# A change to a kernel

A Trainium2 kernel in raw Bass. Each change is traced through the code before it is run; then its result is given, and at the end why.

## The inputs

From the reference program:

~~~python
D_MODEL = 1024
BATCH = 1
SEQ = 256
DEPTH = 2
N_EVEN = (DEPTH + 1) // 2
N_ODD = DEPTH // 2
D_FF = 2816
N_MOD = 9
EPS = 1e-6
ATT_HEADS = 4
ATT_QK_DIM = 64
ATT_V_DIM = 2 * ATT_QK_DIM
QK_COLS = ATT_HEADS * 2 * ATT_QK_DIM
ATT_WIDTH = ATT_HEADS * ATT_V_DIM
Q_BLOCK = 128
POOL_WINDOWS = (2, 4, 8, 16)
POOL_GROUPS = len(POOL_WINDOWS)
POOL_WIDTH = D_MODEL // 2
POOL_GROUP_DIM = POOL_WIDTH // POOL_GROUPS
AB_IN_WIDTH = 2 * QK_COLS + ATT_WIDTH + POOL_WIDTH
MIX_WIDTH = ATT_WIDTH + POOL_WIDTH
CONV_WIDTH = D_MODEL
CONV_K = 3
DN_HEADS = 4
DN_HEAD_DIM = 128
DN_KEY_DIM = DN_HEADS * DN_HEAD_DIM
DN_VAL_DIM = DN_HEADS * DN_HEAD_DIM
DN_CONV = 4
DN_CHUNK = 64
CV_CHANNELS = 512
CV_KERNEL = 31
MLA_HEADS = 4
MLA_Q_LORA = 384
MLA_KV_LORA = 256
MLA_NOPE = 128
MLA_ROPE = 64
MLA_V = 128
ATTN_BLOCK = 128
ROPE_THETA = 10000.0
N_BRANCHES = 3
DEEPNORM_ALPHA = (2 * DEPTH) ** 0.25
DEEPNORM_BETA = (8 * DEPTH) ** -0.25
NORM_EPS = 1e-5
D_IN = sum(IN_SIZES)
def setup_inputs(seed=0):
    out = dict(first_inputs(seed))
    for name, value in second_inputs(seed + 1).items():
        if name != "x":
            out[name + "_2"] = value
    return out
def setup_inputs(seed=0):
    import zlib
    import numpy as np
    out = dict(_drawn_inputs(seed))
    spreads = {}
    factors = {'qk_norm_g': 3.956,
     'lambda_q1': 8.0,
     'lambda_q2': 2.885,
     'subln_g': 2.708,
     'b_gate_2': 8.0,
     'dn_a_log_2': 4.011,
     'dn_dt_bias_2': 3.927,
     'dn_norm_w_2': 8.0,
     'cv_glu_b_2': 8.0,
     'cv_dw_b_2': 8.0,
     'cv_ln_g_2': 8.0,
     'cv_ln_b_2': 8.0,
     'cv_b_pw2_2': 8.0,
     'mla_q_norm_w_2': 8.0,
     'mla_w_uq_2': 2.761,
     'mla_kv_norm_w_2': 8.0}
    for name, (base, spread) in spreads.items():
        noise = np.random.default_rng([zlib.crc32(name.encode()), seed]).standard_normal(out[name].shape)
        drawn = base * np.exp(spread * noise) if base else spread * noise
        out[name] = jnp.asarray(drawn.astype(out[name].dtype))
    for name, factor in factors.items():
        out[name] = (out[name] * factor).astype(out[name].dtype)
    return out
~~~

## The kernel

This version passes the check below. Parts that the changes do not touch are left out, as marked.

~~~python
import math
from contextlib import ExitStack
import concourse.bass as bass
from concourse import mybir
F32 = mybir.dt.float32
F32R = mybir.dt.float32r
BF16 = mybir.dt.bfloat16
I32 = mybir.dt.int32
ALU = mybir.AluOpType
ACT = mybir.ActivationFunctionType
AX = mybir.AxisListType.X
ds = bass.ds
P = 128
T = 256
TT = T // P
D = 1024
KT = D // P
DFF = 2816
PAIRS = DFF // 256
# ... lines 20 to 40 left out
ADA_SLOTS = 6
# ... lines 42 to 45 left out
GATES = 3
MIX_MEM = 12288
def block_kernel(nc, a, out):
    keep = ExitStack()
    with keep:
        def sb(name, shape, dt=F32):
            return keep.enter_context(nc.sbuf_tensor(name, shape, dt))
        def sem(name):
            return keep.enter_context(nc.semaphore(name))
# ... lines 55 to 89 left out
        mix_mem = sb("mix_mem", [P, MIX_MEM])
# ... lines 91 to 110 left out
        class Carve:
            def __init__(self, start=0):
                self.at = start
            def __call__(self, *shape, parts=P):
                n = math.prod(shape)
                assert self.at + n <= MIX_MEM
# ... lines 117 to 119 left out
        ada_acc = carve(6, D)
        gate_row = carve(GATES, D)
        ada_raw = [flat(spare), flat(probs), flat(out_sb)] + [gate_row[:, i, :] for i in range(GATES)]
# ... lines 123 to 127 left out
        a_cols = carve(85)
        b_cols = carve(2, 72)
        c_act = carve(KT)
        mod = carve(18, KT)
        norm_col = carve(6, KT)
# ... lines 133 to 145 left out
        assert carve.at <= 6 * D
# ... lines 147 to 149 left out
        xn = shaped(flat(diag), (TT, D))
        gain_shift = shaped(flat(diag), (2, D))
        x_work = shaped(flat(work), (TT, D))
# ... lines 153 to 192 left out
        ps = keep.enter_context(nc.psum_tensor("ps", [P, 8, 512], F32))
        landed = [sem(f"landed{i}") for i in range(RING)]
        hi_ready = sem("hi_ready")
        lo_ready = sem("lo_ready")
# ... lines 197 to 202 stand in the diff
        gate_in = sem("gate_in")
        gate_mm = sem("gate_mm")
        gate_added = sem("gate_added")
        params_in = sem("params_in")
# ... lines 207 to 210 left out
        const_ready = sem("const_ready")
# ... lines 212 to 214 left out
        c_ready = sem("c_ready")
# ... lines 216 to 317 left out
        class Place:
# ... lines 319 to 321 left out
            def count(self, back=0):
                return 3 * self.turns + (self.n - back)
            def slot(self):
                return self.n % RING
            def turn(self):
                return self.turns + self.n // RING
        def bc(ap, shape):
# ... lines 329 to 335 stand in the diff
            return [j for j in range(width) if (m0 + j) % 3 != 2]
        def gate_blocks(grp):
            m0, width = GROUPS[grp][0:2]
            return [j for j in range(width) if (m0 + j) % 3 == 2]
        def ordered_blocks(grp):
            return gate_blocks(grp) + col_blocks(grp)
# ... lines 342 to 349 stand in the diff
            return 7 + 3 * l + j
        def call_n(l, j):
            return 6 + 3 * l + j
# ... lines 353 to 373 left out
        def _(sp):
            at = Place()
            def slot_free(wait):
                if wait and at.n >= RING:
                    sp.wait_ge(lo_ready, at.count(RING - 1))
                return at.slot()
            def load(src, kt, wait=True):
                s = slot_free(wait)
                n = src.shape[-1]
                dst = raw[s][:, 0:kt * n].rearrange("p (k n) -> p k n", k=kt)
                if kt > 1:
                    sp.dma_start(dst[:, kt // 2:kt, :], src[:, kt // 2:kt, :]).then_inc(landed[s], 16)
                    sp.dma_start(dst[:, 0:kt // 2, :], src[:, 0:kt // 2, :]).then_inc(landed[s], 16)
                else:
                    sp.dma_start(dst[:, :, 0:n // 2], src[:, :, 0:n // 2]).then_inc(landed[s], 16)
                    sp.dma_start(dst[:, :, n // 2:n], src[:, :, n // 2:n]).then_inc(landed[s], 16)
                at.n += 1
            def load_gu(wg, wu, start, half, wait=True):
                s = slot_free(wait)
                dst = raw[s][:].rearrange("p (k n) -> p k n", k=4)
                ks = slice(4 * half, 4 * half + 4)
                sp.dma_start(dst[:, :, 0:256], cols_of(wg, start)[:, ks, :]).then_inc(landed[s], 16)
                sp.dma_start(dst[:, :, 256:512], cols_of(wu, start)[:, ks, :]).then_inc(landed[s], 16)
                at.n += 1
            def cols_of(w, start, n=256):
                return w.rearrange("(k p) n -> p k n", p=P)[:, :, start:start + n] if isinstance(start, int) \
                    else w.rearrange("(k p) n -> p k n", p=P)[:, :, ds(start, n)]
            def rows_of(w, i):
                return w.rearrange("(f k p) n -> p f k n", p=P, k=2)[:, i, :, :] if isinstance(i, int) \
                    else w.rearrange("(f k p) n -> p (f k) n", p=P, k=2)[:, ds(i * 2, 2), :]
# ... lines 404 to 410 stand in the diff
                    load_gu(wg, wu, i * 256 + 256, 0)
                    load_gu(wg, wu, i * 256 + 256, 1)
                    load(rows_of(wd, i), 2)
# ... lines 414 to 417 left out
                with sp.Fori(1, PAIRS - 2) as i:
# ... lines 419 to 423 left out
                sp.wait_ge(x_lo_ready, at_half(c, 1, 1))
                src = rows_of(wd, PAIRS - 1)
                dst = raw_d.rearrange("p (k n) -> p k n", k=2)
                sp.dma_start(dst[:, 0:1, :], src[:, 0:1, :]).then_inc(d_landed, 16)
                sp.dma_start(dst[:, 1:2, :], src[:, 1:2, :]).then_inc(d_landed, 16)
# ... lines 429 to 431 left out
            def ln_gains(l, j):
                for i, part in enumerate("gb"):
                    sp.dma_start(gain_shift[:, i, :], bc(a[f"ln{j + 1}_{part}_2"][ds(l, 1), :], (P, D)))\
# ... lines 435 to 444 left out
            def mix_a1():
                w = a["w_in_c"][0]
                for part in (1, 2, 0):
                    load(cols_of(w, part * D), KT)
                base = at.turns
                with sp.Fori(0, 3) as j:
                    at.turns = base + j
                    for part in (1, 2, 0):
                        load(cols_of(w, j * 256 + (part * D + 256)), KT)
# ... lines 454 to 458 left out
            def load_kr_ab(w):
                s = slot_free(True)
                dst = raw[s][:, 0:KT * KR_AB].rearrange("p (k n) -> p k n", k=KT)
                sp.dma_start(dst[:, :, 0:64], cols_of(w, C_KR, 64)).then_inc(landed[s], 16)
                sp.dma_start(dst[:, :, 64:KR_AB], cols_of(w, C_AB, 8)).then_inc(landed[s], 16)
                at.n += 1
            def lay(name, l):
                w = a[name]
                return w[ds(l, 1)].rearrange("o k n -> (o k) n")
            for t in range(TT):
                sp.dma_start(xt[:, t, :], a["x"][0, t * P:(t + 1) * P, :]).then_inc(x_in, 16)
# ... lines 470 to 474 left out
            for lo_, hi_, src in rows:
                sp.dma_start(a_rows[lo_:hi_, :], src).then_inc(params_in, 16)
            sp.dma_start(b_rows[:, :, :], a["b_ada"].rearrange("l (r p) -> r l p", p=P)).then_inc(params_in, 16)
            def ffn_a(l, i, c, late=False):
                ffn_start(a["ffn_wg"][l, i], a["ffn_wu"][l, i], late)
# ... lines 480 to 486 left out
            assert at.n == A_CHUNKS
            ffn_start(a["ffn1_w_gate_2"][0], a["ffn1_w_up_2"][0])
            with sp.Fori(0, 2) as l:
# ... lines 490 to 502 left out
                for b, name in enumerate(("dn_w_o_2", "cv_w_pw2_2", "mla_w_o_2")):
                    for j in range(4):
                        load(cols_of(w_in, C_GATE + D * b + 256 * j), KT)
                    for j in range(2):
                        load(cols_of(lay(name, l), 512 * j, 512), 4)
                sp.wait_ge(hd_rows, call_h(l, 3) + 1)
# ... lines 509 to 516 left out
                assert at.n == B0 + B_LAYER_CH + EARLY
            for t in range(TT):
                sp.wait_ge(h_ready, at_half(border_b(1, 2), t, 1))
                sp.dma_start(out[0, t * P:(t + 1) * P, :], xt[:, t, :]).then_inc(stored, 16)
            sp.wait_ge(stored, 16 * TT)
        @block.gpsimd
        def _(pool):
            g = nc.gpsimd
# ... lines 525 to 535 stand in the diff
                g.tensor_tensor(rstd[:, 0:n], moment[:, 0:n], half_neg[:, 0:n], ALU.pow).then_inc(done, 1)
            def norm_power(n):
                for t in range(TT):
# ... lines 539 to 544 stand in the diff
            g.memset(half_sel[:], 1.0)
            g.memset(quads[:], 0.0)
            g.iota(count_i[:], pattern=[[1, T]], base=1, channel_multiplier=0)
            pool.drain()
            select(ident[:], ALU.not_equal, 1.0, 0, [[-1, P]], 1)
# ... lines 550 to 565 stand in the diff
                    pool.dma_start(qk_gain[64 * half:64 * half + 64, j:j + 1],
                                   a["qk_norm_g"][0, j, :].rearrange("(p o) -> p o", o=1)).then_inc(params2_in, 16)
            for j, name in enumerate(("lambda_q1", "lambda_k1", "lambda_q2", "lambda_k2")):
                pool.dma_start(lam_in[:, j:j + 1], a[name].rearrange("o p -> p o")).then_inc(params2_in, 16)
            pool.dma_start(pool_w[:, :, :], a["pool_w"].rearrange("o g c d -> c (o g) d")).then_inc(params2_in, 16)
            def head_power(call, n):
                power(call, n, hd_moment, hd_rstd)
            def gate_bias(n, l, m):
                pool.dma_start(gate_row[:, n % GATES, :], bc(a["b_ada"][l:l + 1, D * m:D * m + D], (P, D)))\
                    .then_inc(gate_in, 16)
# ... lines 576 to 581 stand in the diff
                        pool.wait_ge(x_new, 2 * (n - GATES) + 2)
                    gate_bias(n, *divmod(m0 + j, 9))
# ... lines 584 to 590 stand in the diff
                    half = width // 2
                    src = u_in if n == 0 else win[(n + 1) % 2]
                    dst = win[n % 2]
                    g.tensor_tensor(dst[:, n:4, half:T], src[:, n:4, half:T], src[:, n:4, 0:T - half], ALU.add)
                    g.tensor_copy(dst[:, n:4, 0:half], src[:, n:4, 0:half])
# ... lines 596 to 619 left out
            for s in range(LEVELS):
# ... lines 621 to 631 left out
                g.tensor_tensor(levels[:], levels[:], level_tmp, ALU.add)
# ... lines 633 to 648 left out
            def vec(name, l):
                w = a[name]
                return w[ds(l, 1), :].rearrange("o (r p) -> (o r) p", p=P)
            with pool.Fori(0, 2) as l:
# ... lines 653 to 658 left out
                pool.dma_start(rows2[:, :], a["dn_conv_w_2"][ds(l, 1)].rearrange("o j (t p) -> (o j t) p", p=P))\
                    .then_inc(lay_rows, 16)
                pool.dma_start(rows3[:, :], a["cv_dw_w_2"][ds(l, 1)].rearrange("o j (t p) -> (o j t) p", p=P))\
                    .then_inc(lay_rows, 16)
                pool.dma_start(head_par[:, 0, :], bc(a["dn_a_log_2"][ds(l, 1), :], (P, 4))).then_inc(lay_small, 16)
                pool.dma_start(head_par[:, 1, :], bc(a["dn_dt_bias_2"][ds(l, 1), :], (P, 4))).then_inc(lay_small, 16)
# ... lines 665 to 667 left out
                for sh in range(TAPS):
# ... lines 669 to 671 left out
                    for t in (2, 3):
                        wcol = cols3[:, 4 * j + t:4 * j + t + 1]
                        if sh == 0:
                            g.tensor_tensor(conv[:, t, :], glu[:, t, :], bc(wcol, (P, T)), ALU.mult)
                            pool.drain()
                            g.tensor_scalar(conv[:, t, :], conv[:, t, :], cols1[:, CB_DW + t:CB_DW + t + 1], None, ALU.add)
# ... lines 678 to 680 left out
                    if sh:
                        for t in (2, 3):
                            g.tensor_tensor(conv[:, t, sh:T], conv[:, t, sh:T], ptmp[:, t - 2, 0:T - sh], ALU.add)
# ... lines 684 to 686 left out
                pool.dma_start(uq[:, :, :], a["mla_w_uq_2"][ds(l, 1)].rearrange("o (k p) n -> p (o k) n", p=P))\
                    .then_inc(mla_w, 16)
                pool.dma_start(ukv[:, :, :], a["mla_w_ukv_2"][ds(l, 1)].rearrange("o (k p) n -> p (o k) n", p=P))\
# ... lines 690 to 695 left out
        def _(pe):
            at = Place()
            def take(j=0):
                pe.wait_ge(lo_ready, at.count(-j) + 1)
# ... lines 700 to 703 left out
            def split_mm(dst, wh, wl, vh, vl, start, stop_):
                pe.matmul(dst, wh, vh, start=start, stop=False, skip_group_check=True)
                pe.matmul(dst, wh, vl, start=False, stop=False, skip_group_check=True)
                return pe.matmul(dst, wl, vh, start=False, stop=stop_, skip_group_check=True)
            def cols_chunk(bank, vh, vl, kt=KT, n=256, waits=None, order=None, first=0):
# ... lines 709 to 712 left out
                for m in range(n // P):
                    dst = ps[:, bank + m // 2, T * (m % 2):T * (m % 2) + T]
                    for i, k in enumerate(order):
                        if m == 0 and waits is not None:
                            waits(i)
                        last = split_mm(dst, h[:, k, m * P:m * P + P], lw[:, k, m * P:m * P + P],
                                        vh[:, first + k, :], vl[:, first + k, :], i == 0, i == kt - 1)
# ... lines 720 to 722 left out
            def turn_x(c, t, src):
                for half in range(2):
                    pe.wait_ge(h_ready, at_half(c, t, half))
                    for i in range(4):
                        k = 4 * half + i
                        last = pe.transpose(ps[:, 4 + 2 * t + half, i * P:i * P + P], src[:, t, k * P:k * P + P], ident[:])
                    last.then_inc(xt_done, 1)
# ... lines 730 to 738 left out
            def to_model(h, lw, vh, vl, t, first, final):
                n = len(vh)
                for k in range(n):
                    for b in range(2):
                        cols = slice(512 * b, 512 * b + 512)
                        last = split_mm(ps[:, 4 + 2 * t + b, :], vh[k], vl[k], h[:, k, cols], lw[:, k, cols],
                                        first and k == 0, final and k == n - 1)
                return last
            def rows_in(s, k=2):
                return (w_hi[s][:, 0:k * D].rearrange("p (k n) -> p k n", k=k),
                        w_lo[s][:, 0:k * D].rearrange("p (k n) -> p k n", k=k))
            def down(h, lw, t, first=False, final=False):
                return to_model(h, lw, [hid_hi[:, t, k, :] for k in range(2)], [hid_lo[:, t, k, :] for k in range(2)],
                                t, first, final)
# ... lines 753 to 758 left out
            def gate_sum(grp, n):
                j = gate_blocks(grp)[n // 2]
                if n == 0:
                    pe.wait_ge(ada_used, GROUPS[grp][2] + KT * len(gate_blocks(grp)))
# ... lines 763 to 773 left out
            def ffn(f, c, src, src_next, grp=None, params=None):
                def made(i, t):
                    pe.wait_ge(hid_made, f * (2 * PAIRS) + (i * 2 + (t + 1)))
                def gates(n):
                    if grp is not None and n < 2 * len(gate_blocks(grp)):
                        gate_sum(grp, n)
                def pair(i, first=False, with_gates=False):
# ... lines 781 to 795 left out
                    down(*rows_in(s), 0, first)
                    used(down(*rows_in(s), 1, first))
                    if with_gates:
                        gates(2)
# ... lines 800 to 809 stand in the diff
                used(gate_up(s1, 1, 1))
                pair(1, True)
                base = at.turns
                alike = PAIRS - 1 if grp is None else PAIRS - 2
# ... lines 814 to 819 left out
                if grp is not None:
# ... lines 821 to 838 left out
                if grp is not None and col_blocks(grp):
# ... lines 840 to 848 left out
                turn_x(c + 1, 0, src_next)
                pe.wait_ge(hid_lo_ready, f * 12 + (n + 2))
                down(*dw, 1, final=True).then_inc(acc_ready, 1)
            def out_rows(s, ks, t, first=False, final=False):
                xs = slice(t * P, t * P + P)
                return to_model(*rows_in(s, len(ks)), [y_hi[:, k, xs] for k in ks], [y_lo[:, k, xs] for k in ks],
                                t, first, final)
            def head_sums(tiles, src, bank, ready, value):
                pe.wait_ge(ready, value)
                for i in range(tiles):
                    for t in range(TT):
                        c = i * TT + t
                        last = pe.matmul(ps[:, bank, c:c + 1], src[:, i, t * P:t * P + P], ones[:, 0:1],
# ... lines 862 to 869 left out
            def attention(item0, heads, score, v_tiles):
                def scores(it):
# ... lines 872 to 875 left out
                    for j in range(heads):
                        last = pe.matmul(ps[:, 4 + 2 * (it % 2) + j, P * b:P * b + P], ident_b[:], cmask_b[:],
                                         start=False, stop=True, skip_group_check=True)
                    last.then_inc(at_scores, 1)
                def turn(it):
# ... lines 881 to 894 left out
                for it in range(8):
                    turn(it)
# ... lines 897 to 899 left out
            pe.wait_ge(const_ready, 1)
            pe.wait_ge(const_dve, 1)
            pe.wait_ge(params_in, 6 * 16)
# ... lines 903 to 908 stand in the diff
            def mix_a0():
                for j in range(8):
                    bank = j % 3
# ... lines 912 to 943 left out
                def score(h, b, bank):
                    for j in range(2):
                        part = slice(64 * j, 64 * j + 64)
                        pe.matmul(ps[:, bank + j, 0:P * (b + 1)], qk[part, h, P * b:P * b + P],
                                         qk[part, 4 + h, 0:P * (b + 1)], start=True, stop=False,
                                         skip_group_check=True)
# ... lines 950 to 959 left out
                out_rows(s0, (4, 5), 0, first=True)
# ... lines 961 to 964 left out
                used(out_rows(s0, (4, 5), 1, first=True))
# ... lines 966 to 972 left out
                turn_x(2, 0, xn)
                used(out_rows(s3, (2, 3), 1, final=True))
            def mix_a1():
                def turn(j, first):
                    if not first:
                        pe.wait_ge(c_copied, j)
                    cols_chunk(0, x_hi, x_lo)
                    if not first:
                        pe.wait_ge(cx_read, j)
                    cols_chunk(1, x_hi, x_lo)
                    if not first:
                        pe.wait_ge(y_made, j + 2)
                    cols_chunk(2, x_hi, x_lo)
                turn(0, True)
                base = at.turns
                with pe.Fori(1, 4) as j:
                    at.turns = base + j - 1
                    turn(j, False)
# ... lines 991 to 995 left out
                out_rows(s0, (0, 1), 0, first=True)
                used(out_rows(s0, (0, 1), 1, first=True))
# ... lines 998 to 1006 left out
                turn_x(5, 0, xn)
# ... lines 1008 to 1010 left out
            turn_x(1, 1, xn)
# ... lines 1012 to 1015 left out
            turn_x(4, 1, xn)
# ... lines 1017 to 1019 left out
            assert at.n == A_CHUNKS
            def mix_b(l):
# ... lines 1022 to 1088 left out
                for h in range(2):
                    pe.matmul(ps[:, 2 + h, :], ident[:], emat[:, 4 * h:4 * h + 4, :], start=True, stop=True,
                              skip_group_check=True)
                pe.wait_ge(tok_done, l + 1)
                for h in range(2):
                    for i, cs in half(h):
                        last = pe.matmul(ps[:, 6 + h, cs], emat[:, i, :], ident[:], start=(i % 4 == 0), stop=True,
                                         skip_group_check=True)
                    last.then_inc(d_mm, 1)
                for s in range(1, LEVELS):
# ... lines 1099 to 1108 left out
                    if s + 1 < LEVELS:
                        for h in range(2):
                            parts_ready(h)
                            for i, cs in half(h):
                                last = pe.matmul(ps[:, 6 + h, cs], emat[:, i, :], tmat[:, i, :], start=False, stop=True,
                                                 skip_group_check=True)
                            last.then_inc(d_mm, 1)
                    for h in range(2):
                        if s + 1 == LEVELS:
                            parts_ready(h)
                        for i, cs in half(h):
                            last = pe.matmul(ps[:, 2 + h, cs], tmat[:, i, :], emat[:, i, :], start=False, stop=True,
                                             skip_group_check=True)
# ... lines 1122 to 1175 left out
                for i in range(5):
                    for t in range(TT):
                        c = t if i < 3 else 2 + t
                        last = pe.matmul(ps[:, 3, c:c + 1], work[:, i, t * P:t * P + P], ones[:, 0:1],
                                         start=(i == 0 and t == 0), stop=(i in (2, 4)), skip_group_check=True)
# ... lines 1181 to 1215 left out
                def score(h, b, bank):
                    dst = ps[:, bank, 0:P * (b + 1)]
                    pe.matmul(dst, q_nope[:, h, P * b:P * b + P], k_nope[:, h, 0:P * (b + 1)], start=True, stop=False,
                              skip_group_check=True)
                    pe.matmul(dst, q_rope[:, h, P * b:P * b + P], k_rope[:, 0:P * (b + 1)], start=False, stop=False,
                              skip_group_check=True)
# ... lines 1222 to 1227 left out
                for j in range(2):
                    out_rows(slots[j], (j,), 0, first=j == 0)
# ... lines 1230 to 1233 left out
                for j in range(2):
                    used(out_rows(slots[j], (j,), 1, first=j == 0))
# ... lines 1236 to 1242 left out
                turn_x(border_b(l, 1), 0, xt)
                used(out_rows(slots[4], (6, 7), 1, final=True))
            with pe.Fori(0, 2) as l:
# ... lines 1246 to 1254 left out
                turn_x(border_b(l, 0), 1, xt)
# ... lines 1256 to 1259 left out
        def _(act):
# ... lines 1261 to 1263 left out
            def convert():
                s, n = at.slot(), chunk_cols(at.n)
                act.wait_ge(landed[s], 32 * (at.turn() + 1))
                if at.n >= RING:
                    act.wait_ge(chunk_used, at.count(RING - 1))
                f(w_hi[s][:, 0:n], raw[s][:, 0:n], ACT.Copy).then_inc(hi_ready, 1)
                at.n += 1
            def ahead(n):
                while at.n < min(n, limit[0]):
                    convert()
# ... lines 1274 to 1286 left out
            def modulated(c, t):
                act.wait_ge(mod_ready, mod_group(c) + 1)
                for half in range(2):
                    act.wait_ge(xt_done, at_half(c, t, half))
                    for i in range(4):
                        k = 4 * half + i
                        last = f(x_fm[:, t, k, :], turned_x(t, half)[:, i, :], ACT.Identity,
                                 bias=mod[:, 3 * c, k:k + 1], scale=norm_col[:, c, k:k + 1])
                    last.then_inc(w_ready, 1)
# ... lines 1296 to 1299 left out
            def ffn(f_no, b, back, front=None, back_next=None):
# ... lines 1301 to 1306 left out
                def hid_rounded(count, tiles):
                    act.wait_ge(hid_turned, f_no * 12 + count)
                    t0, n = tiles[0], len(tiles)
# ... lines 1310 to 1317 stand in the diff
                with act.Fori(1, PAIRS - 1) as i:
                    at.turns = base + i - 1
                    convert()
# ... lines 1321 to 1350 left out
            f(c_act[:], a_cols[:, 77:85], ACT.Silu).then_inc(c_ready, 1)
            def exps(it, item0, heads, scale):
# ... lines 1353 to 1356 left out
                for j in range(heads):
                    last = f(probs[:, it % 2, j, 0:n], ps[:, 4 + 2 * (it % 2) + j, 0:n], ACT.Exp,
                             bias=negmax[:, it, j:j + 1], scale=scale, accum_out=sums[:, it, j:j + 1])
# ... lines 1360 to 1374 left out
            def y_round(count0, made, src, pair):
                act.wait_ge(y_made, made)
                f(y_hi[:, 2 * pair:2 * pair + 2, :], src[:, 2 * pair:2 * pair + 2, :], ACT.Copy)\
                    .then_inc(y_hi_ready, 1)
            def mix_a0(b):
                for j in range(8):
                    ahead(b + j + 3)
                    chunk_done(b + j)
                    src = ps[:, j % 3, :].rearrange("p (k n) -> p k n", k=2)
                    if j < 4:
                        f(qk[:, 2 * j:2 * j + 2, :], src, ACT.Copy)
                        f(work[:, 2 * j:2 * j + 2, :], src, ACT.Square).then_inc(evac, 1)
# ... lines 1387 to 1389 left out
                    elif j > 5:
                        f(u_in[:, 2 * (j - 6):2 * (j - 6) + 2, :], src, ACT.Copy).then_inc(evac, 1)
# ... lines 1392 to 1396 left out
                for i in range(4):
                    src = ps[:, 2 + i // 2, T * (i % 2):T * (i % 2) + T]
                    col = a_cols[:, 49 + i:50 + i]
                    f(work[:, 4 + i, :], src, ACT.Copy, scale=col)
                    last = f(y_hi[:, 4 + i, :], src, ACT.Copy, scale=col)
# ... lines 1402 to 1420 left out
            def a_ffn(f_no, c):
                if c < 5:
                    ffn(f_no, A_FFN[f_no], lambda: modulated(c, 1), norm_front(c + 1), lambda: modulated(c + 1, 0))
                else:
                    ffn(f_no, A_FFN[f_no], lambda: modulated(c, 1), None, lambda: rounded_x(c + 1, 0))
            def mixer_end(e, c):
# ... lines 1427 to 1430 left out
                modulated(c, 0)
                ahead(e + 6)
                squared(c, 1)
                normed(c, 1)
            act.wait_ge(x_in, 16 * TT)
            for t in range(TT):
# ... lines 1437 to 1444 stand in the diff
            ahead(A_MIX[0] + 3)
            modulated(1, 1)
            mix_a0(A_MIX[0])
# ... lines 1448 to 1451 left out
            modulated(4, 1)
# ... lines 1453 to 1455 left out
            def mix_b(l):
# ... lines 1457 to 1470 left out
                def gate_out(g):
# ... lines 1472 to 1475 left out
                    for i in range(2):
                        m = 2 * j + i
                        last = f(gate[:, m, :], bank(g)[:, T * i:T * i + T], ACT.Sigmoid,
                                 bias=cols1[:, CB_GATE + 8 * br + m:CB_GATE + 8 * br + m + 1])
# ... lines 1480 to 1508 left out
                for g in range(8, 12):
# ... lines 1510 to 1514 left out
                    for i in range(2):
                        t = 2 * p + i
                        c = CB_GLU + 4 * gated + t
                        last = f(sig[:, i, :] if gated else glu[:, t, :], bank(g)[:, T * i:T * i + T],
                                 ACT.Sigmoid if gated else ACT.Identity, bias=cols1[:, c:c + 1])
# ... lines 1520 to 1562 left out
                for i in range(2):
                    act.wait_ge(cv_scaled, l * 2 + (i + 1))
                    for t in (2 * i, 2 * i + 1):
                        f(work[:, 4 + t, :], conv[:, t, :], ACT.Silu, scale=cols1[:, CB_LNG + t:CB_LNG + t + 1],
                          bias=cols1[:, CB_LNB + t:CB_LNB + t + 1])
# ... lines 1568 to 1584 left out
                for i in range(2):
                    src = ps[:, i, :].rearrange("p (k n) -> p k n", k=2)
                    f(work[:, 4 + 2 * i:6 + 2 * i, :], src, ACT.Copy)
                    f(y_hi[:, 4 + 2 * i:6 + 2 * i, :], src, ACT.Copy).then_inc(y_hi_ready, 1)
# ... lines 1589 to 1597 left out
            assert at.n == limit[0]
            with act.Fori(0, 2) as l:
# ... lines 1600 to 1609 left out
                assert at.n == limit[0]
        @block.vector
        def _(dve):
# ... lines 1613 to 1615 left out
            def convert():
                s, n = at.slot(), chunk_cols(at.n)
                dve.wait_ge(hi_ready, at.count() + 1)
# ... lines 1619 to 1621 left out
            def ahead(n):
                while at.n < min(n, limit[0]):
                    convert()
# ... lines 1625 to 1631 left out
            def mean_moments(bank, n, eps, done):
# ... lines 1633 to 1638 left out
                v.tensor_scalar(moment[:, 0:2], small[:, 6:8], 0.0, eps, ALU.max, ALU.add).then_inc(done, 1)
# ... lines 1640 to 1643 left out
            def x_lo_a(c, t):
                ts = slice(t * P, t * P + P)
                for half in range(2):
                    ks = slice(4 * half, 4 * half + 4)
                    dve.wait_ge(w_ready, at_half(c, t, half))
                    v.tensor_copy(x_hi[:, ks, ts], x_fm[:, t, ks, :])
                    dve.drain()
                    lo_of(x_lo[:, ks, ts], x_fm[:, t, ks, :], x_hi[:, ks, ts]).then_inc(x_lo_ready, 1)
            def x_lo_b(c, t):
                ts = slice(t * P, t * P + P)
                for half in range(2):
                    ks = slice(4 * half, 4 * half + 4)
                    dve.wait_ge(x_hi_ready, at_half(c - 6, t, half))
                    lo_of(x_lo[:, ks, ts], ps[:, 4 + 2 * t + half, :].rearrange("p (k n) -> p k n", k=4), x_hi[:, ks, ts])\
                        .then_inc(x_lo_ready, 1)
            def gated_x(c, t):
                v.tensor_tensor(xn[:, t, :], acc(t), gate_row[:, (c - 1) % GATES, :], ALU.mult)
                dve.drain()
                if c < 6:
                    v.tensor_tensor(xt[:, t, :], xt[:, t, :], xn[:, t, :], ALU.add).then_inc(x_new, 1)
                else:
                    for half in range(2):
                        cols = slice(512 * half, 512 * half + 512)
                        v.tensor_tensor(xt[:, t, cols], xt[:, t, cols], xn[:, t, cols], ALU.add).then_inc(h_ready, 1)
            def square_moment(c, t):
                dve.wait_ge(squares, 2 * c + t + 1)
                v.tensor_scalar(n_moment[:, t:t + 1], sq_sum[:, t:t + 1], 1.0 / D, A_EPS, ALU.mult, ALU.add)\
                    .then_inc(moments, 1)
            def centred_x(n, t):
                v.scalar_tensor_tensor(out=xt[:, t, :], in0=xt[:, t, :], scalar=ALPHA, in1=acc(t),
                                       op0=ALU.mult, op1=ALU.add)
# ... lines 1675 to 1680 left out
                v.tensor_scalar(n_moment[:, t:t + 1], mean_var[:, t, 1:2], 0.0, B_EPS, ALU.max, ALU.add)\
# ... lines 1682 to 1686 left out
            def scaled_x(n, t):
                dve.wait_ge(rstd_ready, 2 * n + (t + 1))
                for half in range(2):
                    cols = slice(512 * half, 512 * half + 512)
                    v.scalar_tensor_tensor(out=xt[:, t, cols], in0=x_work[:, t, cols], scalar=n_rstd[:, t:t + 1],
# ... lines 1692 to 1699 stand in the diff
                    v.tensor_scalar(ada_acc[:, j, :], ada_raw[slot], ck, None, ALU.mult).then_inc(ada_used, 1)
                else:
                    v.scalar_tensor_tensor(out=ada_acc[:, j, :], in0=ada_raw[slot], scalar=ck,
                                           in1=ada_acc[:, j, :], op0=ALU.mult, op1=ALU.add).then_inc(ada_used, 1)
            def ada_turned(grp, i):
                v.transpose(turn_row(grp), ada_acc[:, col_blocks(grp)[i], :])
            def ada_summed(grp, i):
                last = v.tensor_reduce(ada_red[:, i, :], turn_row(grp).rearrange("p (c n) -> p c n", n=32), AX, ALU.add)
                if i == len(col_blocks(grp)) - 1:
                    last.then_inc(ada_reduced, 1)
            def ada(grp, n):
                gates = len(gate_blocks(grp))
                for at_ in range(ada_at[0], ada_at[0] + n):
                    dve.drain()
                    block, step = divmod(at_, KT)
                    if block >= gates:
                        block, step = divmod(at_ - KT * gates, KT + 2)
                        block += gates
                    if step < KT:
                        ada_unit(grp, KT * block + step)
                    elif step == KT:
                        ada_turned(grp, block - gates)
                    else:
                        ada_summed(grp, block - gates)
                ada_at[0] += n
            def gate_rest(grp, n):
                j = gate_blocks(grp)[n // 2]
                g = (GROUPS[grp][0] + j) // 3
# ... lines 1728 to 1730 left out
                v.tensor_tensor(gate_row[:, g % GATES, cols], gate_row[:, g % GATES, cols], ps[:, 3, :], ALU.add)\
                    .then_inc(gate_added, 1)
            def mod_finish(grp):
                m0, blocks = GROUPS[grp][0], col_blocks(grp)
                dve.wait_ge(mod_cols_mm, grp + 1)
# ... lines 1736 to 1745 stand in the diff
                    if (m0 + j) % 3 == 1:
                        v.scalar_tensor_tensor(out=norm_col[:, n, :], in0=mod[:, m0 + j, :], scalar=1.0,
                                               in1=a_cols[:, 8 * n:8 * n + 8], op0=ALU.add, op1=ALU.mult)
                dve.drain().then_inc(mod_ready, 1)
            def ffn(f_no, b, back, border, grp=None, params=None):
# ... lines 1751 to 1755 left out
                def hid_rest(count, tiles):
                    dve.wait_ge(hid_hi_ready, f_no * 12 + count)
# ... lines 1758 to 1760 left out
                def pair(i, steps=(0, 0, 0, 0), gates=0):
                    ada(grp, steps[0])
                    convert()
                    ada(grp, steps[1])
# ... lines 1765 to 1767 left out
                    ada(grp, steps[2])
                    convert()
                    made(i, 0)
                    ada(grp, steps[3])
                    made(i, 1)
                    if gates:
# ... lines 1774 to 1781 stand in the diff
                n = PAIRS - 1
                gates = 0
                if grp is None:
                    with dve.Fori(1, n) as i:
# ... lines 1786 to 1792 left out
                        at.n -= 3
                    at.turns = base
                    at.n += 3 * (n - 1)
                else:
# ... lines 1797 to 1814 stand in the diff
                hid_rest(n + 1, (0,))
                if params:
                    params()
                if grp is not None and col_blocks(grp):
                    mod_finish(grp)
                border(lambda: made(n, 1), lambda: hid_rest(n + 2, (1,)), b + FFN_CH)
            def attention(item0, heads, scale):
# ... lines 1822 to 1829 left out
                def weight(it):
# ... lines 1831 to 1844 left out
                    v.scalar_tensor_tensor(out=weights[:, 0:n], in0=probs[:, par, 0, 0:n], scalar=recips[:, it, 0:1],
                                           in1=weights[:, 0:n], op0=ALU.mult, op1=ALU.add).then_inc(at_weights, 1)
# ... lines 1847 to 1851 left out
            def y_rest(count, whole, pair):
                dve.wait_ge(y_hi_ready, count)
                sl = slice(2 * pair, 2 * pair + 2)
                lo_of(y_lo[:, sl, :], whole[:, sl, :], y_hi[:, sl, :]).then_inc(y_lo_ready, 1)
            def head_scales(call, bank, n, inv, eps, meanwhile=None):
                dve.wait_ge(hd_stats, call + 1)
                v.tensor_scalar(moment[:, 0:n], ps[:, bank, 0:n], inv, eps, ALU.mult, ALU.add).then_inc(hd_moment, 1)
# ... lines 1859 to 1865 left out
            v.tensor_copy(a_cols[:], ps[:, 0, 0:85])
            v.tensor_copy(b_cols[:, 0, :], ps[:, 0, 128:200])
            v.tensor_copy(b_cols[:, 1, :], ps[:, 0, 256:328])
            dve.drain().then_inc(cols_ready, 1)
            dve.wait_ge(const_ready, 1)
# ... lines 1871 to 1874 left out
            v.reciprocal(win[1][:, 0, :], win[0][:, 0, :])
            dve.drain()
            for n, width in enumerate(WINDOWS):
# ... lines 1878 to 1896 stand in the diff
            v.tensor_scalar(sub_gain[:], a_cols[:, 48:49], 1.0 - LAM_INIT, None, ALU.mult)
            dve.drain().then_inc(lam_done, 1)
            def border_a(c, f_no):
# ... lines 1900 to 1937 left out
            def mix_a0(b):
# ... lines 1939 to 1947 left out
                v.tensor_scalar(lam[:, 0:1], lam[:, 3:4], -LAM_INIT, None, ALU.add)
# ... lines 1949 to 1968 left out
            def rope_angles():
# ... lines 1970 to 1981 left out
                for part in (part1, part2, two_pi - part1 - part2):
                    dve.drain()
                    v.scalar_tensor_tensor(out=angle, in0=turns_f, scalar=-part, in1=angle, op0=ALU.mult, op1=ALU.add)
                dve.drain()
                v.tensor_scalar(angle, angle, 3.1415925, -3.1415925, ALU.min, ALU.max).then_inc(rope_conv, 1)
            def rope_cosines():
# ... lines 1988 to 1990 left out
                v.tensor_scalar(cos_t[:], cos_t[:], -2.0, 1.0, ALU.mult, ALU.add)
            def mix_a1(b):
                for j in range(4):
# ... lines 1994 to 2000 left out
                    for tap in range(3):
                        for i in range(2):
                            t = 2 * j + i
                            col = a_cols[:, 53 + 8 * tap + t:54 + 8 * tap + t]
                            if tap == 0:
                                v.tensor_scalar(work[:, t, :], vpad[:, i, 0:T], col, None, ALU.mult)
                            else:
                                v.scalar_tensor_tensor(out=work[:, t, :], in0=vpad[:, i, tap:T + tap], scalar=col,
                                                       in1=work[:, t, :], op0=ALU.mult, op1=ALU.add)
# ... lines 2010 to 2034 left out
            def mix_b(l):
# ... lines 2036 to 2154 left out
                v.tensor_tensor(emat[:], bmat[:], bc(ident[:].unsqueeze(1), (P, 8, P)), ALU.add).then_inc(e_first, 1)
# ... lines 2156 to 2240 left out
                v.tensor_tensor(merged[:], merged[:], gate[:], ALU.add).then_inc(branch_free, 1)
                dve.wait_ge(hd_stats, call_h(l, 3) + 1)
                v.tensor_scalar(moment[:, 0:2], ps[:, 3, 0:2], 1.0 / 384, B_EPS, ALU.mult, ALU.add)
                v.tensor_scalar(moment[:, 2:4], ps[:, 3, 2:4], 1.0 / 256, B_EPS, ALU.mult, ALU.add).then_inc(hd_moment, 1)
# ... lines 2245 to 2263 left out
                v.tensor_tensor(k_rope[:], k_rope[:], rot_k, ALU.add).then_inc(rope_done, 1)
# ... lines 2265 to 2269 left out
                for i in range(5):
# ... lines 2271 to 2277 left out
                    if i < 4:
# ... lines 2279 to 2282 left out
                        v.tensor_tensor(merged[:, sl, :], merged[:, sl, :], gate[:, sl, :], ALU.add).then_inc(y_made, 1)
# ... lines 2284 to 2343 left out
~~~

## The check

Each version is built for the chip and then run in the instruction-level simulator with its race detector on. The run must end, and the outputs must be finite and agree with the reference within bounds. A version can fail by a data race, a semaphore race, a deadlock, NaN or inf, wrong values, a read of memory that it has not written, or a refusal by the build. The simulator fills memory that was never written with NaN and refuses most reads of bytes that still belong to an earlier tile.

## Change 1, to the kernel above

~~~diff
--- before.py
+++ after.py
@@ -197,6 +197,7 @@
         chunk_used = sem("chunk_used")
         ada_landed = [sem(f"ada_landed{i}") for i in range(ADA_SLOTS)]
         ada_used = sem("ada_used")
+        scale_used = sem("scale_used")
         ada_reduced = sem("ada_reduced")
         mod_cols_mm = sem("mod_cols_mm")
         mod_ready = sem("mod_ready")
@@ -329,7 +330,7 @@
             return ap.broadcast_to(list(shape))
         def acc(t):
             return ps[:, 4 + 2 * t:6 + 2 * t, :].rearrange("p b n -> p (b n)")
-        GROUPS = ((0, 2, 0), (2, 6, 16), (8, 4, 64), (12, 5, 96), (17, 1, 136))
+        GROUPS = ((0, 1, 0), (2, 6, 8), (8, 4, 56), (12, 5, 88), (17, 1, 128))
         LANDINGS = 3
         def col_blocks(grp):
             m0, width = GROUPS[grp][0:2]
@@ -342,8 +343,8 @@
         def gates_before(grp):
             return 2 * sum(len(gate_blocks(g)) for g in range(1, grp))
         def landing(grp, u):
-            n = GROUPS[grp][2] - GROUPS[1][2] + u
-            return n % LANDINGS, n // LANDINGS + 4
+            n = GROUPS[grp][2] + u
+            return n % LANDINGS, n // LANDINGS + 1
         def turn_row(grp):
             return gate_row[:, (2, 2, 1, 2)[grp], :]
         def border_b(l, j):
@@ -404,7 +405,7 @@
             def ffn_start(wg, wu, late=False):
                 load_gu(wg, wu, 0, 0)
                 if late:
-                    sp.wait_ge(ada_used, 14)
+                    sp.wait_ge(ada_used, 7)
                 load_gu(wg, wu, 0, 1)
             def ffn_rest(wg, wu, wd, c, gains=None):
                 def pair(i):
@@ -525,11 +526,10 @@
             def select(view, op, fill, base, pattern, mult):
                 g.affine_select(out=view, in_=view, compare_op=op, fill=fill, base=base,
                                 pattern=pattern, channel_multiplier=mult)
-            def ada_unit(grp, k, j, slot):
-                l, m = divmod(GROUPS[grp][0] + j, 9)
+            def ada_unit(m, k, slot):
+                l, m = divmod(m, 9)
                 w = a["w_ada"][l].rearrange("(k p) n -> p k n", p=P)
-                src = w[:, k:k + 1, D * m:D * m + D] if isinstance(k, int) else w[:, ds(k, 1), D * m:D * m + D]
-                pool.dma_start(ada_raw[slot].rearrange("p (o n) -> p o n", o=1), src)\
+                pool.dma_start(ada_raw[slot].rearrange("p (o n) -> p o n", o=1), w[:, k:k + 1, D * m:D * m + D])\
                     .then_inc(ada_landed[slot], 16)
             def power(call, n, ready, done):
                 pool.wait_ge(ready, call + 1)
@@ -539,6 +539,9 @@
                     pool.wait_ge(moments, n * 2 + (t + 1))
                     g.tensor_tensor(n_rstd[:, t:t + 1], n_moment[:, t:t + 1], half_neg[:, 0:1], ALU.pow)\
                         .then_inc(rstd_ready, 1)
+            for k in range(LANDINGS):
+                ada_unit(0, k, k)
+                ada_unit(1, k, LANDINGS + k)
             g.memset(ident[:], 0.0)
             g.memset(cmask, 0.0)
             g.memset(half_neg[:], -0.5)
@@ -550,16 +553,19 @@
             select(cmask, ALU.is_ge, NEG, 0, [[-1, P]], 1)
             select(half_sel[:, 0:1], ALU.is_ge, 0.0, QK_DIM - 1, [[0, 1]], -1)
             select(half_sel[:, 1:2], ALU.is_ge, 0.0, -QK_DIM, [[0, 1]], 1)
+            pool.drain().then_inc(const_ready, 1)
+            def first_units(ks):
+                for k in ks:
+                    pool.wait_ge(ada_used, k - LANDINGS + 1)
+                    ada_unit(0, k, k % LANDINGS)
+                    pool.wait_ge(scale_used, k - LANDINGS + 1)
+                    ada_unit(1, k, LANDINGS + k % LANDINGS)
+            first_units(range(LANDINGS, LANDINGS + 2))
             for d in range(-3, 4):
                 select(quads[:], ALU.not_equal, 1.0, 32 * d, [[-1, P]], 1)
                 pool.drain()
             pool.drain().then_inc(const_ready, 1)
-            for k in range(KT):
-                for j in range(2):
-                    u = 2 * k + j
-                    if u >= ADA_SLOTS:
-                        pool.wait_ge(ada_used, u - ADA_SLOTS + 1)
-                    ada_unit(0, k, j, u % ADA_SLOTS)
+            first_units(range(LANDINGS + 2, KT))
             norm_power(0)
             for half in range(2):
                 for j in range(2):
@@ -576,6 +582,7 @@
             def ada_group(grp):
                 m0, width, unit0 = GROUPS[grp]
                 pool.wait_ge(ada_used, unit0)
+                pool.wait_ge(scale_used, KT)
                 for j in gate_blocks(grp):
                     n = (m0 + j) // 3
                     if n >= GATES:
@@ -584,7 +591,7 @@
                 for u in range(KT * width):
                     if u >= LANDINGS:
                         pool.wait_ge(ada_used, unit0 + u - LANDINGS + 1)
-                    ada_unit(grp, u % KT, ordered_blocks(grp)[u // KT], landing(grp, u)[0])
+                    ada_unit(m0 + ordered_blocks(grp)[u // KT], u % KT, landing(grp, u)[0])
             def windows():
                 pool.wait_ge(evac, 8)
                 for n, width in enumerate(WINDOWS):
@@ -800,10 +807,10 @@
                 s0 = take()
                 x_ready(c, 0, 0)
                 gate_up(s0, 0, 0)
+                turn_x(c, 1, src)
                 s1 = take(1)
                 x_ready(c, 0, 1)
                 gate_up(s1, 1, 0).then_inc(gu_ready, 1)
-                turn_x(c, 1, src)
                 x_ready(c, 1, 0)
                 used(gate_up(s0, 0, 1))
                 x_ready(c, 1, 1)
@@ -903,6 +910,15 @@
             pe.transpose(ps[:, 0, 0:85], a_rows[:], ident[0:85, 0:85])
             pe.transpose(ps[:, 0, 128:200], b_rows[:, 0, :], ident[0:72, 0:72])
             pe.transpose(ps[:, 0, 256:328], b_rows[:, 1, :], ident[0:72, 0:72]).then_inc(rows_turned, 1)
+            pe.wait_ge(c_ready, 1)
+            for k in range(KT):
+                slot = LANDINGS + k % LANDINGS
+                pe.wait_ge(ada_landed[slot], 16 * (k // LANDINGS + 1))
+                for t in range(KT):
+                    last = pe.matmul(ps[:, 2, t:t + 1], ada_raw[slot][:, t * P:t * P + P], c_act[:, k:k + 1],
+                                     start=(k == 0 and t == 0), stop=(k == KT - 1), skip_group_check=True)
+                last.then_inc(scale_used, 1)
+            pe.wait_ge(const_ready, 2)
             mod_cols(0)
             turn_x(0, 0, xn)
             ffn(0, 0, xn, xn, 1)
@@ -1310,8 +1326,8 @@
                     f(hid_hi[:, t0:t0 + n, :, :], ps[:, 2, 2 * P * t0:2 * P * (t0 + n)]
                       .rearrange("p (t k n) -> p t k n", t=n, k=2), ACT.Copy).then_inc(hid_hi_ready, 1)
                 ahead(b + 3)
+                back()
                 silu(0, 0, None)
-                back()
                 ahead(b + 4)
                 silu(0, 1, b + 1)
                 base = at.turns
@@ -1437,8 +1453,9 @@
                 squared(0, t)
             normed(0, 0)
             normed(0, 1)
+            ahead(1)
+            modulated(0, 0)
             ahead(2)
-            modulated(0, 0)
             a_ffn(0, 0)
             act.wait_ge(lam_mm, 1)
             f(lam[:, 1:3], ps[:, 2, 400:402], ACT.Exp).then_inc(lam_exp, 1)
@@ -1692,8 +1709,8 @@
                                            in1=gain_shift[:, 1, cols], op0=ALU.mult, op1=ALU.add).then_inc(h_ready, 1)
             ada_at = [0]
             def ada_unit(grp, u):
-                j, k = (ordered_blocks(grp)[u // KT], u % KT) if grp else (u % 2, u // 2)
-                slot, turn = landing(grp, u) if grp else (u % ADA_SLOTS, u // ADA_SLOTS + 1)
+                j, k = ordered_blocks(grp)[u // KT], u % KT
+                slot, turn = landing(grp, u)
                 dve.wait_ge(ada_landed[slot], turn * 16)
                 ck = c_act[:, k:k + 1]
                 if k == 0:
@@ -1736,10 +1753,10 @@
                 got = ps[:, 3, 0:32 * len(blocks)].rearrange("p (i t q) -> p i t q", t=KT, q=4)
                 bias = b_cols.rearrange("p l (j t) -> p (l j) t", t=KT)
                 for i in range(0, len(blocks), 2):
-                    m = m0 + blocks[i]
+                    m, two = m0 + blocks[i], min(2, len(blocks) - i)
                     for q in range(4):
                         qs = slice(32 * q, 32 * q + 32)
-                        v.tensor_tensor(mod[qs, m:m + 2, :], got[qs, i:i + 2, :, q], bias[qs, m:m + 2, :], ALU.add)
+                        v.tensor_tensor(mod[qs, m:m + two, :], got[qs, i:i + two, :, q], bias[qs, m:m + two, :], ALU.add)
                 dve.drain()
                 for j in blocks:
                     n = (m0 + j) // 3
@@ -1774,8 +1791,8 @@
                         gate_rest(grp, 1)
                     convert()
                 ahead(b + 3)
+                back()
                 made(0, 0)
-                back()
                 ahead(b + 4)
                 made(0, 1)
                 base = at.turns
@@ -1797,18 +1814,19 @@
                     gates = 2 * len(gate_blocks(grp))
                     total = KT * GROUPS[grp][1] + 2 * len(col_blocks(grp))
                     ada_at[0] = 0
-                    first = (0, 5, 0, 3, 0)[grp]
-                    ada(grp, first)
+                    late = 2 if grp == 1 else 0
                     for i in range(1, n):
-                        count = (total - first) * i // (n - 1) - (total - first) * (i - 1) // (n - 1)
+                        count = (total - late) * i // (n - 1) - (total - late) * (i - 1) // (n - 1)
                         pair(i, tuple((count + part) // 4 for part in (3, 1, 2, 0)), gates if i == n - 1 else 0)
-                    assert ada_at[0] == total
+                    assert ada_at[0] == total - late
                     if gates > 2:
                         gate_rest(grp, 2)
                 dve.wait_ge(d_hi_ready, f_no + 1)
                 lo_of(d_lo, raw_d, d_hi).then_inc(d_lo_ready, 1)
                 ahead(b + FFN_CH)
                 hid_rest(n, (0, 1))
+                if grp is not None:
+                    ada(grp, late)
                 if gates > 3:
                     gate_rest(grp, 3)
                 made(n, 0)
@@ -1878,19 +1896,22 @@
                 v.tensor_scalar(inv_count[:, n, :], win[1][:, 0, :], 1.0 / width, None, ALU.max)
             dve.wait_ge(c_ready, 1)
             for k in range(KT):
-                ada_unit(0, 2 * k)
-                ada_unit(0, 2 * k + 1)
+                ada_unit(0, k)
                 dve.drain()
                 if k in (1, 2):
                     square_moment(0, k - 1)
-            for i in range(2):
-                ada_turned(0, i)
-                dve.drain()
-                ada_summed(0, i)
-                dve.drain()
-            ahead(2)
+            dve.wait_ge(scale_used, KT)
+            ada_turned(0, 0)
+            dve.drain()
+            ada_summed(0, 0)
+            ahead(1)
+            v.tensor_tensor(mod[:, 1, :], ps[:, 2, 0:KT], b_cols[:, 0, KT:2 * KT], ALU.add)
+            dve.drain()
+            v.scalar_tensor_tensor(out=norm_col[:, 0, :], in0=mod[:, 1, :], scalar=1.0, in1=a_cols[:, 0:8],
+                                   op0=ALU.add, op1=ALU.mult)
             mod_finish(0)
             x_lo_a(0, 0)
+            ahead(2)
             dve.wait_ge(params2_in, 9 * 16)
             v.tensor_tensor(lam_prod[:, 0:1], lam_in[:, 0:1], lam_in[:, 1:2], ALU.mult)
             v.tensor_tensor(lam_prod[:, 1:2], lam_in[:, 2:3], lam_in[:, 3:4], ALU.mult)
~~~

### Trace

1. Hunks in order.
- `scale_used` is a new semaphore.
- `GROUPS` shrinks group 0 to block 0; unit offsets become 0, 8, 56, 88, 128. `landing` covers group 0 too, on slots 0..2.
- SP's late wait on `ada_used` drops from 14 to 7.
- Pool `ada_unit` takes a block number. Six units are issued before the memsets.
- `const_ready` is raised twice, with `first_units` around the second raise. `ada_group` also waits `scale_used` 8.
- PE `ffn` moves `turn_x(c, 1, src)` ahead of `take(1)`.
- PE start-up computes block 1 by matmul into bank 2, columns 0..7.
- ACT and DVE move `back()` before the first `silu`/`made`; `ahead(1)`/`ahead(2)` are split around the first modulation.
- DVE `mod_finish` accepts an odd block count. `first` becomes `late`, which defers two steps of group 1.
- DVE start-up builds `mod[:, 1, :]` and `norm_col[:, 0, :]` directly.

2. Offsets and landings. Widths 1, 6, 4, 5, 1 times 8 give 8, 48, 32, 40, 8, so the starts 0, 8, 56, 88, 128 are right. Group 0 units 0..7 use slots 0,1,2,0,1,2,0,1: three landings on slots 0 and 1, two on slot 2. Group 1 unit 0 has n=8: slot 2, turn 3, which is slot 2's third landing. Unit 1: n=9, slot 0, turn 4, also right. Slots 3..5 get landings only from block 1, and PE waits `16 * (k // LANDINGS + 1)`; k=7 is slot 4, turn 3, value 48. The numbers agree.

3. Is a slot overwritten before its reader is done? For k=3 Pool waits `ada_used` 1 and `scale_used` 1, which release unit 0 of each stream; for k=7 both are 5, releasing unit 4. Group 1 waits `ada_used` 8 before its first three loads, then 8+u-2. `gate_bias` for m=2 and m=5 writes `gate_row` 0 and 1, formerly slots 3 and 4; `pool.wait_ge(scale_used, KT)` orders it after PE's last read.

4. Do the six early DMAs collide with the constants now set up after them? Previously the same slots were loaded right after Pool's constants, with no wait for the PE or DVE readers of `ident`, `cmask`, `count_i` or of the row tables. Such an alias would already have raced there, so those buffers are disjoint from the slots.

5. Block 1 arithmetic. `pe.matmul(ps[:, 2, t:t + 1], ada_raw[slot][:, t * P:...], c_act[:, k:k + 1], ...)` gives, at partition p and column t, the sum over input rows for output feature 128t+p. That is the layout of `mod[:, m, t]`. Bias `b_cols[:, 0, KT:2 * KT]` is rows 8..15, block 1. `norm_col[:, 0, :]` uses `a_cols[:, 0:8]`, the same as `mod_finish` for n=0.

6. Does `start=(k == 0 and t == 0)` lose sums? Per the Trainium skill's PSUM page, the first flag clears the written bits of the whole bank over the written quadrants. Columns 1..7 at k=0 then find clear bits and overwrite; k=1..7 accumulate. No second start falls inside the group, so nothing is cleared midway.

7. Bank 2 against DVE's read. DVE waits `scale_used` 8, attached to the last matmul of k=7; matmuls complete in program order by the skill's TensorE page. PE then goes on to `mod_cols(0)`, read from bank 3, and `turn_x(0, 0)` in banks 4 and 5. Its FFN work first passes `x_ready(c, 0, 0)`, fed by `x_lo_a(0, 0)`, which DVE issues after reading bank 2. The hidden users of bank 2 come later still.

8. `turn_row(0)` is `gate_row` 2, which is slot 5, read by PE at k=2 and 5. `dve.wait_ge(scale_used, KT)` stands before `ada_turned(0, 0)`. A drain separates transpose and reduce, and `ada_summed(0, 0)` raises `ada_reduced` because i = 0 = len-1. In `mod_finish(0)` `two` is 1, so `mod[:, 0:1]` only is written, and its final drain also covers `norm_col` before `mod_ready`.

9. `const_ready` twice: both raises are on Pool, in order. Level 1 covers `ident`, `cmask`, `half_sel`, `count_i`. `quads` is finished before level 2, which PE awaits before `mod_cols(0)`. Any hidden reader of `quads` at level 1 is left out.

10. Start-up cycle? PE raises `rows_turned` before waiting `c_ready`, so DVE gives `cols_ready` and ACT gives `c_ready`. Pool's waits for k=3,4 need `ada_used` 2 and `scale_used` 2; DVE needs only `const_ready` 1 and PE's loop runs before its level 2 wait. Then k=5..7, then `norm_power(0)` with moments sent at DVE k=1,2. ACT does `ahead(1)`, `modulated(0, 0)`, `ahead(2)`; DVE does `ahead(1)`, `mod_finish`, `x_lo_a`, `ahead(2)`. Chunk 0 loads without `ada_used`; chunk 1 waits 7, which DVE reaches alone. No loop.

11. The moved `turn_x` and `back`. PE now transposes t=1 before `gu_ready`; ACT modulates t=1 before `silu(0, 0)`, DVE follows `w_ready`, then `made(0, 0)`. The order is consistent on all three. `ahead(b+4)` still comes after `back`, so release of s0 through `x_ready(c, 1, 0)` can happen. Banks 6 and 7 are reused by `down` only after `x_ready(c, 1, ...)`, which follows both readers. `h_ready` for t=1 comes from the preceding border or norm, whose lines are partly left out; nothing printed makes it need `gu_ready`.

12. `late`. Group 1: total 56, 54 over nine pairs, 6 each as 2+1+2+1; `ada_at` = 54. Steps 54 and 55 map to (3, 8) and (3, 9): transpose, sum of the last block. Could `gate_bias` n=2 hit `gate_row` 2 meanwhile, since `ada_used` 56 is already reached? Group 2's later loads wait 57, reached only in the next FFN, so Pool must serve norm 1 before that group; its moments follow this sum on DVE. Could PE's `mod_cols(1)` block the `hid_rest(n)` that now precedes the sum? Bank 3 must first be released by `gate_rest(grp, 3)`, already after `hid_rest(n)`. Closed.

13. Other groups have `late` 0: 36, 48 and 8 steps, each sum ending at total.

14. No fault stands. The riskiest new access is DVE's read of `ps[:, 2, 0:KT]`, closed by `dve.wait_ge(scale_used, KT)`. A pass is forecast, with residual doubt over hidden border lines and `mod_cols`.

Verdict before the run: it passes the check (chance of passing: 82 in 100).

### Result

The version passed the check. It also gave the right result on a Trainium2 chip.

## Why change 1 passed

A near version failed with a data race:

~~~text
RaceCondition: Single-core race (core 0)
WRITE(mix_mem) without proper synchronization with prior op READ(mix_mem) which is PE instruction #44, but this WRITE is only synchronized with PE instructions through #35.
Prior Instruction I-2105 :  PE Matmult wait:S[ada_landed5]>=32 out=[dt.float32@ps_set+1024:[[4096, 128], [1, 1]]] in=[dt.float32@mix_mem_set+11886:[[12288, 128], [1, 1]], dt.float32@mix_mem_set+8192:[[12288, 128], [1, 128]]] start_tensor_calc=False stop_tensor_calc=False tile_size=(128, 128) tile_position=(0, 0) 
Current Instruction I-10170 : DVE StreamTranspose out=[dt.float32@mix_mem_set+8192:[[12288, 128], [1, 1024]]] in=[dt.float32@mix_mem_set:[[12288, 128], [1, 1024]]] 
~~~

From that version to this one:

~~~diff
--- before.py
+++ after.py
@@ -1901,9 +1901,9 @@
                 if k in (1, 2):
                     square_moment(0, k - 1)
+            dve.wait_ge(scale_used, KT)
             ada_turned(0, 0)
             dve.drain()
             ada_summed(0, 0)
             ahead(1)
-            dve.wait_ge(scale_used, KT)
             v.tensor_tensor(mod[:, 1, :], ps[:, 2, 0:KT], b_cols[:, 0, KT:2 * KT], ALU.add)
             dve.drain()
~~~

The new PE loop reads block 1 from slots 3 to 5, and slot 5 is `gate_row[:, 2, :]`, which `turn_row(0)` also returns. `ada_turned(0, 0)` therefore overwrites an operand that PE reads at k = 2 and k = 5. Here `dve.wait_ge(scale_used, KT)` stands before that transpose. `last.then_inc(scale_used, 1)` raises the count once per k, so 8 means every block 1 matmul has finished.

The near version has the same wait after `ada_summed(0, 0)`: late enough for the transpose to race, still ahead of the read of `ps[:, 2, 0:KT]`. Its message pairs the write at `mix_mem_set+8192` with I-2105, a matmul reading that address under `ada_landed5>=32`. That is k = 5, t = 0: 16 * (5 // 3 + 1) = 32.

The bound #35 also follows: three transposes plus 32 matmuls for k = 0 to 3. Pool issues `ada_unit(0, 7, ...)` after its k = 6 wait for `scale_used` 4. DVE's own units thus order it after k = 3 and no further; k = 5 starts after 3 + 40 instructions, as #44.

The deciding rule comes from the message: a write must be ordered after the prior read of those bytes. The aliasing comes from the code.

The trace in hindsight. Step 8 decided it: it names `gate_row` 2 as slot 5, PE's reads at k = 2 and 5, and the wait ahead of `ada_turned(0, 0)`. Step 14 ranked the `ps[:, 2, 0:KT]` read riskier; the same wait guards it, and also in the near version.

Step 10 is false in "waits 7, which DVE reaches alone". The seventh increment needs unit 6, which Pool issues after its k = 5 wait for `scale_used` 3, so PE must have finished k = 2. PE's loop does not wait on chunk 1, so no cycle follows.

Steps 4, 7, 11 and 12 rested partly on left-out lines; the simulator pass supports them for its run. The correct chip result is separate evidence.

To carry over. When a new engine starts reading a staging slot that doubles as another engine's scratch, check that the reader's final completion count is awaited before the first scratch write, not just before the result is read.
